# A change to a kernel

A Trainium2 kernel in Tile for eight cores. Each change is traced through the code before it is run; then its result is given, and at the end why.

## The inputs

From the reference program:

~~~python
D_MODEL = 1024
BATCH = 1
SEQ = 256
DEPTH = 2
CHUNK = 64
N_MIXERS = 2
LRU_WIDTH = D_MODEL
LRU_BLOCKS = 8
LRU_BLOCK = LRU_WIDTH // LRU_BLOCKS
CONV_WIDTH = 4
LRU_C = 8.0
FOX_HEADS = 16
FOX_HEAD_DIM = D_MODEL // FOX_HEADS
Q_BLOCK = 2 * CHUNK
D_FF = 7 * D_MODEL // 2
N_EXPERTS = 8
TOP_K = 2
RMS_EPS = 1e-6
N_LRU = (DEPTH + 1) // 2
N_FOX = DEPTH // 2
N_DENSE = (DEPTH + 1) // 2
N_MOE = DEPTH // 2
kernel_name = "hybrid_rglru_fox_moe_trunk"
_drawn_inputs = setup_float32
def setup_float32(seed: int = 0) -> dict:
    key = jax.random.key(0)
    ks = jax.random.split(key, 24)
    f32 = jnp.float32
    nrm = lambda k, shape, s: jax.random.normal(k, shape, f32) * s
    D = D_MODEL
    u = jax.random.uniform(ks[8], (N_LRU, LRU_WIDTH), f32, minval=0.9, maxval=0.999)
    a0 = u ** (1.0 / LRU_C)
    log_lambda = jnp.log(a0) - jnp.log1p(-a0)
    return {
        "x": nrm(ks[0], (BATCH, SEQ, D), 1.0),
        "norm_mix": 1.0 + nrm(ks[1], (DEPTH, D), 0.01),
        "norm_ffn": 1.0 + nrm(ks[2], (DEPTH, D), 0.01),
        "lru_w_in": nrm(ks[3], (N_LRU, D, 2 * LRU_WIDTH), D ** -0.5),
        "lru_conv_w": nrm(ks[4], (N_LRU, CONV_WIDTH, LRU_WIDTH), CONV_WIDTH ** -0.5),
        "lru_conv_b": nrm(ks[5], (N_LRU, LRU_WIDTH), 0.01),
        "lru_w_a": nrm(ks[6], (N_LRU, LRU_BLOCKS, LRU_BLOCK, LRU_BLOCK), LRU_BLOCK ** -0.5),
        "lru_b_a": nrm(ks[7], (N_LRU, LRU_WIDTH), 0.01),
        "lru_w_x": nrm(ks[9], (N_LRU, LRU_BLOCKS, LRU_BLOCK, LRU_BLOCK), LRU_BLOCK ** -0.5),
        "lru_b_x": nrm(ks[10], (N_LRU, LRU_WIDTH), 0.01),
        "lru_log_lambda": log_lambda,
        "lru_w_out": nrm(ks[11], (N_LRU, LRU_WIDTH, D), LRU_WIDTH ** -0.5),
        "fox_w_in": nrm(ks[12], (N_FOX, D, 4 * D + FOX_HEADS), D ** -0.5),
        "fox_b_f": jax.random.uniform(ks[13], (N_FOX, FOX_HEADS), f32, minval=1.0, maxval=6.0),
        "fox_q_gain": 1.0 + nrm(ks[14], (N_FOX, FOX_HEAD_DIM), 0.01),
        "fox_k_gain": 1.0 + nrm(ks[15], (N_FOX, FOX_HEAD_DIM), 0.01),
        "fox_w_out": nrm(ks[16], (N_FOX, D, D), D ** -0.5),
        "ffn_w_gate": nrm(ks[17], (N_DENSE, D, D_FF), D ** -0.5),
        "ffn_w_up": nrm(ks[18], (N_DENSE, D, D_FF), D ** -0.5),
        "ffn_w_down": nrm(ks[19], (N_DENSE, D_FF, D), D_FF ** -0.5),
        "moe_router": nrm(ks[20], (N_MOE, D, N_EXPERTS), D ** -0.5),
        "moe_w_gate": nrm(ks[21], (N_MOE, N_EXPERTS, D, D_FF), D ** -0.5),
        "moe_w_up": nrm(ks[22], (N_MOE, N_EXPERTS, D, D_FF), D ** -0.5),
        "moe_w_down": nrm(ks[23], (N_MOE, N_EXPERTS, D_FF, D), D_FF ** -0.5),
    }
def setup_float32(seed=0):
    import zlib
    import numpy as np
    out = dict(_drawn_inputs(seed))
    spreads = {}
    factors = {'lru_b_a': 8.0, 'lru_b_x': 4.031, 'fox_q_gain': 4.012, 'fox_k_gain': 4.042}
    for name, (base, spread) in spreads.items():
        noise = np.random.default_rng([zlib.crc32(name.encode()), seed]).standard_normal(out[name].shape)
        drawn = base * np.exp(spread * noise) if base else spread * noise
        out[name] = __import__('jax').numpy.asarray(drawn.astype(out[name].dtype))
    for name, factor in factors.items():
        out[name] = (out[name] * factor).astype(out[name].dtype)
    return out
def setup_inputs():
    return {k: jnp.asarray(v).astype(jnp.bfloat16) for k, v in setup_float32(0).items()}
~~~

## The kernel

This version passes the check below. Parts that the changes do not touch are left out, as marked.

~~~python
from concourse import mybir
from concourse.masks import make_identity
import concourse.bass as bass
BF = mybir.dt.bfloat16
F32 = mybir.dt.float32
HF = mybir.dt.float16
ACTF = mybir.ActivationFunctionType
ALU = mybir.AluOpType
AX = mybir.AxisListType
ALLC = ("core_a", "core_b", "hbm")
G = [list(range(8))]
EPS = 1e-6
NEG = -1.0e30
def input_shard_spec():
    return {
# ... lines 16 to 21 left out
        "lru_b_x": (None, ALLC),
        "lru_log_lambda": (None, ALLC),
        "lru_w_out": (None, None, ALLC),
        "fox_w_out": (None, None, ALLC),
# ... lines 26 to 31 stand in the diff
    }
def kernel(tc, ins, outs):
    nc = tc.nc
    S, D, FF, E = 256, 1024, 448, 8
    FT, FP = 4, 112
    bulk_dmas = []
    def bulk(out, in_, depth=2):
        i = nc.sync.dma_start(out=out, in_=in_)
        if len(bulk_dmas) >= depth:
            tc.add_manual_dep(i.ins, bulk_dmas[-depth].ins.name,
                              mybir.DependencyInfo(mybir.DependencyClass.Sync, mybir.DependencyReason.DATA),
# ... lines 43 to 58 stand in the diff
                n = mybir.dt.size(dt)
                for d in shape[1:]:
                    n *= d
                if n <= 512 or name.endswith("_r") or name == "x0s":
                    return ap0.tile(shape, dt, name=name, tag=tag or name)
                if n <= 1056:
                    return p1k.tile(shape, dt, name=name, tag="t1k")
                if n <= 2048:
                    return p2k.tile(shape, dt, name=name, tag="t2k")
                return p4k.tile(shape, dt, name=name, tag="t4k")
        def bank(name, dt=F32, n=512):
            return pp.tile([128, n], dt, name=name, tag="b")
# ... lines 71 to 77 stand in the diff
        q.dma_start(out=prm[16:18, :], in_=ins["norm_ffn"][:, :])
        nc.sync.dma_start(out=prm[18:19, :], in_=ins["norm_mix"][1:2, bass.ds(pid * 128, 128)])
        q.dma_start(out=prm[32:36, :], in_=ins["lru_conv_w"][0])
        for r, nm in ((36, "lru_conv_b"), (37, "lru_b_a"), (38, "lru_b_x"), (39, "lru_log_lambda")):
            q.dma_start(out=prm[r : r + 1, :], in_=ins[nm][:, :])
        for r, nm in ((40, "fox_q_gain"), (41, "fox_k_gain")):
# ... lines 84 to 92 left out
        q.dma_start(out=w_a[:, 1, :], in_=ins["lru_w_x"][0, 0])
        xs = ap.tile([128, 2, 128], BF, name="xs")
        nc.sync.dma_start(out=xs[:], in_=ins["x"][0][:, bass.ds(pid * 128, 128)].rearrange("(n p) d -> p n d", p=128))
        bf2 = cp.tile([128, 2], BF, name="bf2")
# ... lines 97 to 109 stand in the diff
        wqkg = wp.tile([128, 8, 3, 128], BF, name="wqkg")
        wvf = wp.tile([128, 8, 130], BF, name="wvf")
        fw = ins["fox_w_in"][0]
        for j, blk in ((0, 0), (1, 1), (2, 3)):
            bulk(wqkg[:, :, j, :], fw[:, bass.ds(pid * 128 + blk * D, 128)].rearrange("(k p) c -> p k c", p=128))
        bulk(wvf[:, :, 0:128], fw[:, bass.ds(pid * 128 + 2 * D, 128)].rearrange("(k p) c -> p k c", p=128))
# ... lines 116 to 140 stand in the diff
        nc.vector.tensor_copy(pv[:], pps[:, 0:48])
        g_ffn0, g_ffn1, g_mix1 = pv[:, 16:17], pv[:, 17:18], pv[:, 18:19]
        sp = cp.tile([128, 8], F32, name="sp")
# ... lines 144 to 151 stand in the diff
        psp4 = cp.tile([128, 1], F32, name="psp4")
        nc.vector.tensor_scalar(psp4[:], sp[:, 5:6], 4.0, None, ALU.mult)
        hb = cp.tile([128, 2], F32, name="hb")
        nc.vector.tensor_scalar(hb[:], pv[:, 37:39], 0.5, None, ALU.mult)
        qg = cp.tile([128, 1], F32, name="qg")
        nc.vector.tensor_scalar(qg[:], pv[:, 40:41], 0.125, None, ALU.mult)
        def allgather(name, mine, small=None):
            every = ap.tile([128, 8, S], mine.dtype, name=name)
            shared = [every[:]]
            if small is not None:
                sev = ap.tile([128, 8, 2], F32, name=name + "_ss")
                shared.append(sev[:])
            with tc.collective(replica_groups=G, shared_outs=shared, sems=len(shared)) as cc:
                inc = cc.remote_dma_broadcast_einops(every[:], mine, remote_sem=cc.sems[0], repeat="R p f -> S p R f")
                if small is not None:
                    inc2 = cc.remote_dma_broadcast_einops(sev[:], small, remote_sem=cc.sems[1], repeat="R p f -> S p R f")
                cc.wait_inc(cc.sems[0], inc, acquire=[every[:]])
                if small is not None:
                    cc.wait_inc(cc.sems[1], inc2, acquire=[sev[:]])
            if small is None:
                return every
            return every, sev
        epst = cp.tile([128, 1], F32, name="epst")
        nc.vector.memset(epst[:], EPS)
        two = cp.tile([128, 1], F32, name="two")
        nc.vector.memset(two[:], 2.0)
        def rsqrt(out, in_, name):
# ... lines 179 to 193 stand in the diff
            o = ap.tile([128, 2], F32, name=name + "_lso")
            nc.vector.tensor_copy(o[:], ps[:, 0:2])
            return o
# ... lines 197 to 204 stand in the diff
            for n in range(2):
                nc.tensor.matmul(ps[:, n * 128 : n * 128 + 128], lhsT=rb[:, n], rhs=identf[:], start=True, stop=True)
            rs = ap.tile([128, S], F32, name=name + "_rs")
            nc.scalar.copy(rs[:], ps[:, 0:S])
            return rs, rt
        def norms_all(sev, name):
            ss = ap.tile([128, 2], F32, name=name + "_sst")
            nc.vector.tensor_reduce(ss[:], sev[:].rearrange("p r n -> p n r"), AX.X, ALU.add)
            return norms(ss[:], name)
        def finish(name, ps, resid, g):
            xr = ap.tile([128, S], F32, name=name + "_r")
# ... lines 216 to 220 left out
        for hk in range(2):
            tp = bank("tp", BF, 1024)
# ... lines 223 to 226 left out
            src = tp[:].rearrange("p (k t) -> p k t", k=4)
            for kk in range(4):
                k = hk * 4 + kk
                if hk == 0:
                    nc.vector.tensor_scalar(xT[:, k], src[:, kk], pv[:, k : k + 1], None, ALU.mult)
                else:
                    nc.scalar.mul(xT[:, k], src[:, kk], pv[:, k : k + 1])
# ... lines 234 to 240 stand in the diff
        x0s = ap.tile([128, S], F32, name="x0s")
        nc.vector.tensor_copy(x0s[:], tps[:, 0:S])
        yx = bank("yx")
# ... lines 244 to 246 left out
        rs0, _ = norms(ss0[:], "n0")
        xpad = ap.tile([128, S + 4], F32, name="xpad")
        nc.vector.memset(xpad[:, 0:4], 0.0)
        nc.vector.tensor_tensor(xpad[:, 4:], yx[:, S:], rs0[:], ALU.mult)
# ... lines 251 to 257 stand in the diff
            nc.vector.scalar_tensor_tensor(xc[:], xpad[:, 1 + j : 1 + j + S], pv[:, 32 + j : 33 + j], xc[:], ALU.mult, ALU.add)
        xcb = ap.tile([128, S], HF, name="xcb")
        nc.vector.tensor_copy(xcb[:], xc[:])
        gp = bank("gp")
        for j in range(2):
# ... lines 263 to 284 stand in the diff
        nc.vector.tensor_tensor_scan(hs[:], aa[:], bb[:], 0.0, ALU.mult, ALU.add)
        g1 = ap.tile([128, S], HF, name="g1")
        nc.vector.tensor_tensor(g1[:], hs[:], gy[:], ALU.mult)
        g1a = allgather("g1a", g1[:])
        def out_proj(name, w, acts, resid, g):
            ps = bank(name + "_ps")
            for k in range(8):
                nc.tensor.matmul(ps[:, 0:S], lhsT=w[:, k, :], rhs=acts[:, k], start=(k == 0), stop=(k == 7))
            return finish(name, ps[:, 0:S], resid, g)
# ... lines 294 to 296 left out
        for hj in range(2):
            gpt, upt = bank("fg"), bank("fu")
# ... lines 299 to 306 left out
            if hj == 0:
                rs1, _ = norms_all(x1e, "n1")
        af = ap.tile([FP, FT, S], HF, name="af")
        rs1b = rs1[0:FP].unsqueeze(1).broadcast_to([FP, 2, S])
        for hj in range(2):
# ... lines 312 to 318 stand in the diff
        def rs_partials(name, banks, resid, g):
            snd = ap.tile([128, 8, S], HF, name=name + "_snd")
            for i, b in enumerate(banks):
                dst = snd[:, 2 * i : 2 * i + 2].rearrange("p a t -> p (a t)")
                if i % 2 == 0:
                    nc.vector.tensor_copy(dst, b[:])
                else:
                    nc.scalar.copy(dst, b[:])
            rcv = ap.tile([128, 8, S], HF, name=name + "_rcv")
            with tc.collective(replica_groups=G, shared_outs=[rcv[:]], sems=1) as cc:
                (r,) = cc.sems
                inc = cc.remote_dma_broadcast_einops(rcv[:], snd[:], remote_sem=r, rearrange="R p S f -> S p R f")
                cc.wait_inc(r, inc, acquire=[rcv[:]])
            ps = bank(name + "_sum")
            for k in range(8):
                nc.tensor.matmul(ps[:, 0:S], lhsT=ident[:], rhs=rcv[:, k], start=(k == 0), stop=(k == 7))
            if g is None:
                xn = ap.tile([128, S], BF, name=name + "_b")
                nc.vector.tensor_tensor(xn[:], ps[:, 0:S], resid[:], ALU.add)
                return xn
            return finish(name, ps[:, 0:S], resid, g)
        dbanks = []
        for i in range(4):
            b = bank("fd")
            for a in range(2):
                dt = 2 * i + a
                for j in range(FT):
# ... lines 346 to 351 stand in the diff
        for j in range(2):
            for k in range(8):
                nc.tensor.matmul(qk[:, j * S : j * S + S], lhsT=wqkg[:, k, j, :], rhs=x2a[:, k], start=(k == 0), stop=(k == 7))
        rs2, rt = norms_all(x2e, "n2")
# ... lines 356 to 363 left out
        for n in range(2):
            nc.vector.scalar_tensor_tensor(fz[:, n], vf[:, n * S + 128 : n * S + 130], rt[:, n : n + 1], bf2[:], ALU.mult, ALU.add)
        fa = ap.tile([128, 4], F32, name="fa")
# ... lines 367 to 375 stand in the diff
        nc.vector.tensor_copy(lhi[:], lf[:])
        llo = ap.tile([128, 4], BF, name="llo")
        nc.vector.tensor_tensor(llo[:], lf[:], lhi[:], ALU.subtract)
# ... lines 379 to 384 stand in the diff
        nc.vector.tensor_tensor(qk2[:], qks[:], qks[:], ALU.mult)
        qss = bank("qss")
        nc.tensor.matmul(qss[:], lhsT=bones[:], rhs=qk2[:].rearrange("p j t -> p (j t)"), start=True, stop=True)
# ... lines 388 to 398 left out
        for n in range(2):
            for h in range(2):
                nc.vector.tensor_scalar(vz[:, n, h, h * 64 : h * 64 + 64], vf[:, n * S + h * 64 : n * S + h * 64 + 64], rt[:, n : n + 1], None, ALU.mult)
        gs = ap.tile([128, S], F32, name="gs")
# ... lines 403 to 409 stand in the diff
        dg = ap.tile([128, 2, 2, 128], HF, name="dg")
        for qb in range(2):
            sc = bank("sc")
            nk = (qb + 1) * 128
            for h in range(2):
                o = sc[:, h * S : h * S + nk]
                nc.tensor.matmul(o, lhsT=qz[:, h, qb * 128 : qb * 128 + 128], rhs=kn[:, 0:nk], start=True, stop=False)
                for n in range(qb + 1):
                    for hl in range(2):
                        nc.tensor.matmul(o[:, n * 128 : nk], lhsT=lfb[:, hl, n * 2 + h, :], rhs=ucum[:, n, n * 128 : nk], start=False, stop=False)
                nc.tensor.matmul(o[:, qb * 128 : nk], lhsT=ident[:], rhs=cmask[:], start=False, stop=True)
# ... lines 421 to 427 stand in the diff
                nc.vector.tensor_scalar(dg[:, qb, h], ident[:], rsm[:, h : h + 1], None, ALU.mult)
        pT = ap.tile([128, 6, 128], HF, name="pT")
        ptp = [bank("ptp0"), bank("ptp1")]
        slots = [(0, 0, 0), (0, 1, 0), (1, 0, 0), (1, 0, 1), (1, 1, 0), (1, 1, 1)]
        for i, (qb, h, kb) in enumerate(slots):
# ... lines 433 to 438 left out
        for qb in range(2):
            mm = [(i, s) for i, s in enumerate(slots) if s[0] == qb]
            for c, (i, (_, h, kb)) in enumerate(mm):
                nc.tensor.matmul(oT[:, qb * 128 : qb * 128 + 128], lhsT=vz[:, kb, h, :], rhs=pT[:, i], start=(c == 0), stop=(c == len(mm) - 1))
        gsg = ap.tile([128, S], F32, name="gsg")
        nc.vector.tensor_scalar(gth[:], gth[:], 1.0, None, ALU.add)
        nc.vector.reciprocal(gsg[:], gth[:])
# ... lines 446 to 528 stand in the diff
~~~

## The check

Each version is built for the chip and then run in the instruction-level simulator with its race detector on. The run must end, and the outputs must be finite and agree with the reference within bounds. A version can fail by a data race, a semaphore race, a deadlock, NaN or inf, wrong values, a read of memory that it has not written, or a refusal by the build. The simulator fills memory that was never written with NaN and refuses most reads of bytes that still belong to an earlier tile. Tile gives a tile its slot at its first write; tiles of one tag take their slots in the order in which the code first writes them, while other ready work may be reordered; a deadlock over slots is found when the kernel is built.

## Change 1, to the kernel above

~~~diff
--- before.py
+++ after.py
@@ -26,6 +26,7 @@
         "ffn_w_gate": (None, None, ALLC),
         "ffn_w_up": (None, None, ALLC),
         "ffn_w_down": (None, ALLC, None),
+        "moe_router": (None, ALLC, None),
         "moe_w_gate": (None, None, None, ALLC),
         "moe_w_up": (None, None, None, ALLC),
         "moe_w_down": (None, None, ALLC, None),
@@ -43,16 +44,35 @@
                               reason="keep the DMA queue short")
         bulk_dmas.append(i)
         return i
+    from contextlib import ExitStack
+    early = ExitStack()
     with (
         tc.sbuf_pool(name="const", bufs=1) as cp,
-        tc.sbuf_pool(name="act", bufs=1) as ap0,
-        tc.sbuf_pool(name="t1k", bufs=14) as p1k,
-        tc.sbuf_pool(name="t2k", bufs=6) as p2k,
-        tc.sbuf_pool(name="t4k", bufs=8) as p4k,
-        tc.sbuf_pool(name="wts", bufs=1) as wp,
-        tc.sbuf_pool(name="moew", bufs=3) as mw,
+        tc.sbuf_pool(name="moea", bufs=1) as ma,
         tc.psum_pool(name="ps", bufs=8) as pp,
     ):
+        fp = early.enter_context(tc.sbuf_pool(name="ffnw", bufs=1))
+        wp = early.enter_context(tc.sbuf_pool(name="wts", bufs=1))
+        ap0 = early.enter_context(tc.sbuf_pool(name="act", bufs=1))
+        p1k = early.enter_context(tc.sbuf_pool(name="t1k", bufs=10))
+        p2k = early.enter_context(tc.sbuf_pool(name="t2k", bufs=5))
+        p4k = early.enter_context(tc.sbuf_pool(name="t4k", bufs=4))
+        act_state = {"last": None, "pending": None}
+        NOSYNC = mybir.DependencyInfo(mybir.DependencyClass.NoSync, mybir.DependencyReason.DATA)
+        def act(*args, **kw):
+            i = nc.scalar.activation(*args, **kw)
+            if act_state["pending"] is not None:
+                tc.add_manual_dep(i.ins, act_state["pending"].ins.name, NOSYNC, reason="table set")
+                act_state["pending"] = None
+            act_state["last"] = i
+            return i
+        def table(name):
+            p = nc.scalar.preload_act_table_set(name)
+            if act_state["last"] is not None:
+                tc.add_manual_dep(p.ins, act_state["last"].ins.name, NOSYNC, reason="table set")
+            act_state["pending"] = p
+        LNEXP = "natural_log_exp_and_others"
+        table(LNEXP)
         class ap:
             @staticmethod
             def tile(shape, dt, name, tag=None):
@@ -71,7 +91,7 @@
         pid = nc.sync.partition_id()
         xt = ap.tile([128, 2, D], BF, name="xt")
         nc.sync.dma_start(out=xt[:], in_=ins["x"][0].rearrange("(n p) d -> p n d", p=128))
-        prm = cp.tile([48, 128], BF, name="prm")
+        prm = ap0.tile([48, 128], BF, name="prm")
         nc.vector.memset(prm[:], 0.0)
         q = nc.scalar
         q.dma_start(out=prm[0:16, :], in_=ins["norm_mix"][:, :].rearrange("l (k p) -> (l k) p", p=128))
@@ -97,13 +117,13 @@
         nc.sync.dma_start(out=bf2[:], in_=ins["fox_b_f"][:, bass.ds(pid * 2, 2)].partition_broadcast(128) if False else ins["fox_b_f"][:, bass.ds(pid * 2, 2)].broadcast_to([128, 2]))
         wo1 = wp.tile([128, 8, 128], BF, name="wo1")
         bulk(wo1[:], ins["lru_w_out"][0].rearrange("(k p) c -> p k c", p=128))
-        wfg = wp.tile([128, 8, FF], BF, name="wfg")
-        wfu = wp.tile([128, 8, FF], BF, name="wfu")
+        wfg = fp.tile([128, 8, FF], BF, name="wfg")
+        wfu = fp.tile([128, 8, FF], BF, name="wfu")
         for w, nm in ((wfg, "ffn_w_gate"), (wfu, "ffn_w_up")):
             for hk in range(2):
                 bulk(w[:, hk * 4 : hk * 4 + 4, :],
                      ins[nm][0].rearrange("(k p) f -> p k f", p=128)[:, hk * 4 : hk * 4 + 4, :])
-        wfd = wp.tile([FP, FT, D], BF, name="wfd")
+        wfd = fp.tile([FP, FT, D], BF, name="wfd")
         for hk in range(2):
             bulk(wfd[:, hk * 2 : hk * 2 + 2, :],
                  ins["ffn_w_down"][0].rearrange("(k p) f -> p k f", p=FP)[:, hk * 2 : hk * 2 + 2, :])
@@ -116,25 +136,48 @@
         bulk(wvf[:, :, 128:130], fw[:, bass.ds(pid * 2 + 4 * D, 2)].rearrange("(k p) c -> p k c", p=128))
         wo2 = wp.tile([128, 8, 128], BF, name="wo2")
         bulk(wo2[:], ins["fox_w_out"][0].rearrange("(k p) c -> p k c", p=128))
-        wr = wp.tile([128, 8, E], BF, name="wr")
-        bulk(wr[:], ins["moe_router"][0].rearrange("(k p) e -> p k e", p=128))
+        wr = cp.tile([128, E], BF, name="wr")
+        nc.scalar.dma_start(out=wr[:], in_=ins["moe_router"][0])
+        gbc = cp.tile([128, 128], BF, name="gbc")
+        nc.scalar.dma_start(out=gbc[:], in_=ins["norm_ffn"][1:2, :].broadcast_to([128, 128]))
+        WB = 2 * 7168 + 8192
+        def load_expert(pool, e, off):
+            wg = pool.tile([128, 8, FF], BF, name="wg%d" % e, offset=off)
+            wu = pool.tile([128, 8, FF], BF, name="wu%d" % e, offset=off + 7168)
+            wd = pool.tile([128, FT, D], BF, name="wd%d" % e, offset=off + 14336)
+            nc.vector.memset(wd[0:64, 3, :], 0.0)
+            for w, nm in ((wg, "moe_w_gate"), (wu, "moe_w_up")):
+                for hk in range(2):
+                    bulk(w[:, hk * 4 : hk * 4 + 4, :],
+                         ins[nm][0, e].rearrange("(k p) f -> p k f", p=128)[:, hk * 4 : hk * 4 + 4, :])
+            src = ins["moe_w_down"][0, e]
+            bulk(wd[:, 0:3, :], src[0:384, :].rearrange("(k p) f -> p k f", p=128))
+            bulk(wd[64:128, 3, :], src[384:448, :])
+            return wg, wu, wd
+        experts = [load_expert(ma, e, e * WB) for e in range(4)]
         ident = cp.tile([128, 128], BF, name="ident")
         make_identity(nc, ident[:])
-        ones = cp.tile([128, 128], BF, name="ones")
-        nc.vector.memset(ones[:], 1.0 / D)
-        bones = cp.tile([128, 128], BF, name="bones")
+        bones = ap0.tile([128, 128], BF, name="bones")
         nc.vector.memset(bones[:], 0.0)
         for h in range(2):
             nc.vector.memset(bones[h * 64 : h * 64 + 64, h * 64 : h * 64 + 64], 1.0 / 64)
-        ucum = cp.tile([128, 2, S], BF, name="ucum")
+        ucum = ap0.tile([128, 2, S], BF, name="ucum")
         nc.gpsimd.memset(ucum[:], -1.0)
         for n in range(2):
             nc.gpsimd.affine_select(out=ucum[:, n, :], in_=ucum[:, n, :], pattern=[[1, S]], compare_op=ALU.is_ge,
                                     fill=0.0, base=-128 * n, channel_multiplier=-1)
-        cmask = cp.tile([128, 128], BF, name="cmask")
+        cmask = ap0.tile([128, 128], BF, name="cmask")
         nc.gpsimd.memset(cmask[:], 0.0)
         nc.gpsimd.affine_select(out=cmask[:], in_=cmask[:], pattern=[[-1, 128]], compare_op=ALU.is_ge,
                                 fill=NEG, base=0, channel_multiplier=1)
+        one128 = cp.tile([128, 128], BF, name="one128")
+        nc.vector.memset(one128[:], 1.0)
+        ustr = cp.tile([128, 128], BF, name="ustr")
+        nc.gpsimd.memset(ustr[:], 1.0)
+        nc.gpsimd.affine_select(out=ustr[:], in_=ustr[:], pattern=[[1, 128]], compare_op=ALU.is_gt,
+                                fill=0.0, base=0, channel_multiplier=-1)
+        iot = cp.tile([128, 512], HF, name="iot")
+        nc.gpsimd.iota(iot[:], pattern=[[1, 512]], base=0, channel_multiplier=0, allow_small_or_imprecise_dtypes=True)
         pps = bank("pps", BF, 1024)
         nc.tensor.transpose(pps[:, 0:48], prm[:], ident[0:48, 0:48])
         pv = cp.tile([128, 48], F32, name="pv")
@@ -144,8 +187,8 @@
         nc.vector.tensor_scalar(sp[:, 0:1], pv[:, 39:40], -1.0, None, ALU.mult)
         nc.vector.tensor_scalar(sp[:, 1:2], sp[:, 0:1], 0.0, None, ALU.max)
         nc.vector.scalar_tensor_tensor(sp[:, 2:3], sp[:, 0:1], -1.0, sp[:, 0:1], ALU.mult, ALU.min)
-        nc.scalar.activation(sp[:, 3:4], sp[:, 2:3], ACTF.Exp)
-        nc.scalar.activation(sp[:, 4:5], sp[:, 3:4], ACTF.Ln, bias=1.0)
+        act(sp[:, 3:4], sp[:, 2:3], ACTF.Exp)
+        act(sp[:, 4:5], sp[:, 3:4], ACTF.Ln, bias=1.0)
         nc.vector.tensor_tensor(sp[:, 5:6], sp[:, 1:2], sp[:, 4:5], ALU.add)
         nsp4 = cp.tile([128, 1], F32, name="nsp4")
         nc.vector.tensor_scalar(nsp4[:], sp[:, 5:6], -4.0, None, ALU.mult)
@@ -179,15 +222,15 @@
             n = in_.free_size()
             ln = ap.tile([128, n], F32, name=name + "_ln")
             lnv = ln[:]
-            nc.scalar.activation(lnv, in_, ACTF.Ln, bias=epst[:])
-            nc.scalar.activation(out, lnv, ACTF.Exp, scale=-0.5)
+            act(lnv, in_, ACTF.Ln, bias=epst[:])
+            act(out, lnv, ACTF.Exp, scale=-0.5)
         ones1 = cp.tile([128, 1], F32, name="ones1")
         nc.vector.memset(ones1[:], 1.0)
-        identf = cp.tile([128, 128], F32, name="identf")
+        identf = ap0.tile([128, 128], F32, name="identf")
         nc.vector.tensor_copy(identf[:], ident[:])
         def local_ss(xr, name):
             sq = ap.tile([128, S], F32, name=name + "_sq")
-            nc.scalar.activation(sq[:], xr, ACTF.Square)
+            act(sq[:], xr, ACTF.Square)
             ps = bank(name + "_lss")
             for n in range(2):
                 nc.tensor.matmul(ps[:, n : n + 1], lhsT=sq[:, n * 128 : n * 128 + 128], rhs=ones1[:], start=True, stop=True)
@@ -197,8 +240,8 @@
         def norms(ss, name):
             rt = ap.tile([128, 2], F32, name=name + "_rt")
             ln = ap.tile([128, 2], F32, name=name + "_lnt")
-            nc.scalar.activation(ln[:], ss, ACTF.Ln, bias=epst[:], scale=1.0 / D)
-            nc.scalar.activation(rt[:], ln[:], ACTF.Exp, scale=-0.5)
+            act(ln[:], ss, ACTF.Ln, bias=epst[:], scale=1.0 / D)
+            act(rt[:], ln[:], ACTF.Exp, scale=-0.5)
             rb = ap.tile([128, 2, 128], F32, name=name + "_rb")
             nc.vector.tensor_copy(rb[:], rt[:].unsqueeze(2).broadcast_to([128, 2, 128]))
             ps = bank(name + "_rsp")
@@ -234,7 +277,7 @@
         ss0 = ap.tile([128, 2], F32, name="ss0")
         for n in range(2):
             junk = p2k.tile([128, D], BF, name="junk", tag="t2k")
-            nc.scalar.activation(junk[:], xt[:, n], ACTF.Square, accum_out=ss0[:, n : n + 1])
+            act(junk[:], xt[:, n], ACTF.Square, accum_out=ss0[:, n : n + 1])
         tps = bank("tps", BF, 1024)
         for n in range(2):
             nc.tensor.transpose(tps[:, n * 128 : n * 128 + 128], xs[:, n, :], ident[:])
@@ -251,7 +294,7 @@
         yy = ap.tile([128, S], F32, name="yy")
         nc.vector.tensor_tensor(yy[:], yx[:, 0:S], rs0[:], ALU.mult)
         gy = ap.tile([128, S], F32, name="gy")
-        nc.scalar.activation(gy[:], yy[:], ACTF.Gelu_apprx_tanh)
+        act(gy[:], yy[:], ACTF.Gelu_apprx_tanh)
         xc = ap.tile([128, S], F32, name="xc")
         nc.vector.tensor_scalar(xc[:], xpad[:, 1 : 1 + S], pv[:, 32:33], pv[:, 36:37], ALU.mult, ALU.add)
         for j in range(1, 4):
@@ -263,22 +306,23 @@
             nc.tensor.matmul(gp[:, j * S : j * S + S], lhsT=w_a[:, j, :], rhs=xcb[:], start=True, stop=True)
         th = ap.tile([128, 2, S], F32, name="th")
         for j in range(2):
-            nc.scalar.activation(th[:, j], gp[:, j * S : j * S + S], ACTF.Tanh, bias=hb[:, j : j + 1], scale=0.5)
+            act(th[:, j], gp[:, j * S : j * S + S], ACTF.Tanh, bias=hb[:, j : j + 1], scale=0.5)
         tl = ap.tile([128, S], F32, name="tl")
-        nc.scalar.activation(tl[:], th[:, 0], ACTF.Tanh, bias=psp4[:], scale=psp4[:])
+        act(tl[:], th[:, 0], ACTF.Tanh, bias=psp4[:], scale=psp4[:])
+        table(LNEXP)
         aa = ap.tile([128, S], F32, name="aa")
-        nc.scalar.activation(aa[:], th[:, 0], ACTF.Exp, bias=nsp4[:], scale=nsp4[:])
+        act(aa[:], th[:, 0], ACTF.Exp, bias=nsp4[:], scale=nsp4[:])
         gx = ap.tile([128, S], F32, name="gx")
         nc.vector.scalar_tensor_tensor(gx[:], th[:, 1], 1.0, xc[:], ALU.add, ALU.mult)
         nc.vector.tensor_scalar(tl[:], tl[:], 1e-18, None, ALU.max)
         l1 = ap.tile([128, S], F32, name="l1")
-        nc.scalar.activation(l1[:], tl[:], ACTF.Ln)
+        act(l1[:], tl[:], ACTF.Ln)
         l2 = ap.tile([128, S], F32, name="l2")
-        nc.scalar.activation(l2[:], tl[:], ACTF.Ln, scale=2.0, bias=two[:])
+        act(l2[:], tl[:], ACTF.Ln, scale=2.0, bias=two[:])
         lv = ap.tile([128, S], F32, name="lv")
         nc.vector.tensor_tensor(lv[:], l1[:], l2[:], ALU.subtract)
         ml = ap.tile([128, S], F32, name="ml")
-        nc.scalar.activation(ml[:], lv[:], ACTF.Exp, scale=0.5)
+        act(ml[:], lv[:], ACTF.Exp, scale=0.5)
         bb = ap.tile([128, S], F32, name="bb")
         nc.vector.tensor_tensor(bb[:], ml[:], gx[:], ALU.mult)
         hs = ap.tile([128, S], F32, name="hs")
@@ -312,7 +356,7 @@
             z = ap.tile([FP, 2, S], F32, name="z", tag="z%d" % hj)
             nc.vector.tensor_tensor(z[:], gps[hj][0:FP].rearrange("p (j t) -> p j t", j=2), rs1b, ALU.mult)
             sg = ap.tile([FP, 2, S], F32, name="sg", tag="sg%d" % hj)
-            nc.scalar.activation(sg[:], z[:], ACTF.Silu)
+            act(sg[:], z[:], ACTF.Silu)
             u = ap.tile([FP, 2, S], F32, name="u", tag="u%d" % hj)
             nc.vector.tensor_tensor(u[:], ups[hj][0:FP].rearrange("p (j t) -> p j t", j=2), rs1b, ALU.mult)
             nc.vector.tensor_tensor(af[:, hj * 2 : hj * 2 + 2], sg[:], u[:], ALU.mult)
@@ -346,6 +390,7 @@
                     nc.tensor.matmul(b[:, a * S : a * S + S], lhsT=wfd[:, j, dt * 128 : dt * 128 + 128], rhs=af[:, j],
                                      start=(j == 0), stop=(j == FT - 1))
             dbanks.append(b)
+        table(LNEXP)
         x2b, x2q, x2s = rs_partials("x2", dbanks, x1s, g_mix1)
         x2a, x2e = allgather("x2a", x2b[:], x2q[:])
         qk = bank("qk")
@@ -367,9 +412,9 @@
         fzf = fz[:].rearrange("p a b -> p (a b)")
         nc.vector.scalar_tensor_tensor(fa[:], fzf, -1.0, fzf, ALU.mult, ALU.min)
         fe = ap.tile([128, 4], F32, name="fe")
-        nc.scalar.activation(fe[:], fa[:], ACTF.Exp)
+        act(fe[:], fa[:], ACTF.Exp)
         fl = ap.tile([128, 4], F32, name="fl")
-        nc.scalar.activation(fl[:], fe[:], ACTF.Ln, bias=1.0)
+        act(fl[:], fe[:], ACTF.Ln, bias=1.0)
         lf = ap.tile([128, 4], F32, name="lf")
         nc.vector.scalar_tensor_tensor(lf[:], fzf, 0.0, fl[:], ALU.min, ALU.subtract)
         lhi = ap.tile([128, 4], BF, name="lhi")
@@ -379,6 +424,11 @@
         lfb = ap.tile([128, 2, 4, 128], BF, name="lfb")
         nc.vector.tensor_copy(lfb[:, 0], lhi[:].unsqueeze(2).broadcast_to([128, 4, 128]))
         nc.vector.tensor_copy(lfb[:, 1], llo[:].unsqueeze(2).broadcast_to([128, 4, 128]))
+        x2tp = bank("x2tp")
+        for n in range(2):
+            nc.tensor.transpose(x2tp[:, n * 128 : n * 128 + 128], x2s[:, n * 128 : n * 128 + 128], identf[:])
+        x2t = ap0.tile([128, 2, 128], F32, name="x2t")
+        nc.vector.tensor_copy(x2t[:].rearrange("p a b -> p (a b)"), x2tp[:, 0:S])
         qks = ap.tile([128, 2, S], F32, name="qks")
         nc.vector.tensor_tensor(qks[:], qk[:].rearrange("p (j t) -> p j t", j=2), rs2[:].unsqueeze(1).broadcast_to([128, 2, S]), ALU.mult)
         qk2 = ap.tile([128, 2, S], HF, name="qk2")
@@ -403,7 +453,7 @@
         nc.vector.tensor_tensor(gs[:], gT[:, 0:S], rs2[:], ALU.mult)
         nc.vector.tensor_scalar(gs[:], gs[:], -80.0, None, ALU.max)
         gth = ap.tile([128, S], F32, name="gth")
-        nc.scalar.activation(gth[:], gs[:], ACTF.Exp, scale=-1.0)
+        act(gth[:], gs[:], ACTF.Exp, scale=-1.0)
         pr = ap.tile([128, 2, 2, S], HF, name="pr")
         mx = ap.tile([128, 2, 2], F32, name="mx")
         sm = ap.tile([128, 2, 2], F32, name="sm")
@@ -421,7 +471,7 @@
             scv = sc[:].rearrange("p (h k) -> p h k", h=2)[:, :, 0:nk]
             nc.vector.tensor_reduce(mx[:, qb], scv, AX.X, ALU.max, negate=True)
             for h in range(2):
-                nc.scalar.activation(pr[:, qb, h, 0:nk], scv[:, h], ACTF.Exp, bias=mx[:, qb, h : h + 1], accum_out=sm[:, qb, h : h + 1])
+                act(pr[:, qb, h, 0:nk], scv[:, h], ACTF.Exp, bias=mx[:, qb, h : h + 1], accum_out=sm[:, qb, h : h + 1])
             rsm = ap.tile([128, 2], F32, name="rsm", tag="rsm%d" % qb)
             nc.vector.reciprocal(rsm[:], sm[:, qb])
             for h in range(2):
@@ -446,83 +496,200 @@
         og = ap.tile([128, S], HF, name="og")
         nc.vector.tensor_tensor(og[:], oT[:, 0:S], gsg[:], ALU.mult)
         oga = allgather("oga", og[:])
-        x3b, x3q, x3s = out_proj("x3", wo2, oga, x2s, g_ffn1)
-        x3a, x3e = allgather("x3a", x3b[:], x3q[:])
-        rs3, _ = norms_all(x3e, "n3")
-        hn = ap.tile([128, 8, S], HF, name="hn")
+        wrf = cp.tile([128, E], F32, name="wrf")
+        nc.vector.tensor_copy(wrf[:], wr[:])
+        psT = bank("psT")
         for k in range(8):
-            nc.vector.tensor_tensor(hn[:, k], x3a[:, k], rs3[:], ALU.mult)
-        lg = bank("lg")
+            nc.tensor.matmul(psT[:, 0:S], lhsT=wo2[:, k, :], rhs=oga[:, k], start=(k == 0), stop=(k == 7))
+        x3T = ap.tile([128, S], F32, name="x3T")
+        nc.vector.tensor_tensor(x3T[:], psT[:, 0:S], x2s[:], ALU.add)
+        x3gT = ap.tile([128, S], F32, name="x3gT")
+        nc.vector.tensor_scalar(x3gT[:], x3T[:], g_ffn1, None, ALU.mult)
+        sq3 = ap.tile([128, S], F32, name="sq3")
+        act(sq3[:], x3T[:], ACTF.Square)
+        lps = bank("lps")
+        for n in range(2):
+            t = slice(n * 128, n * 128 + 128)
+            nc.tensor.matmul(lps[:, n * 16 : n * 16 + 8], lhsT=x3gT[:, t], rhs=wrf[:], start=True, stop=True)
+            nc.tensor.matmul(lps[:, n * 16 + 8 : n * 16 + 9], lhsT=sq3[:, t], rhs=ones1[:], start=True, stop=True)
+        lsm = cp.tile([128, 2, 9], F32, name="lsm")
+        nc.vector.tensor_copy(lsm[:], lps[:, 0:32].rearrange("p (n c) -> p n c", n=2)[:, :, 0:9])
+        pst = bank("pst")
         for n in range(2):
             for k in range(8):
-                nc.tensor.matmul(lg[:, n * 8 : n * 8 + 8], lhsT=hn[:, k, n * 128 : n * 128 + 128], rhs=wr[:, k, :], start=(k == 0), stop=(k == 7))
-        ls = ap.tile([128, 2, 8], F32, name="ls")
-        nc.vector.tensor_copy(ls[:].rearrange("p a b -> p (a b)"), lg[:, 0:16])
-        m8 = ap.tile([128, 2, 8], F32, name="m8")
+                nc.tensor.matmul(pst[:, n * 128 : n * 128 + 128], lhsT=oga[:, k, n * 128 : n * 128 + 128], rhs=wo2[:, k, :],
+                                 start=(k == 0), stop=(k == 7))
+        x3t = cp.tile([128, 2, 128], F32, name="x3t")
+        nc.vector.tensor_tensor(x3t[:], pst[:, 0:S].rearrange("p (n d) -> p n d", n=2), x2t[:], ALU.add)
+        x3g = ap0.tile([128, 2, 128], BF, name="x3g")
+        nc.vector.tensor_tensor(x3g[:], x3t[:], gbc[:].unsqueeze(1).broadcast_to([128, 2, 128]), ALU.mult)
+        x3a = cp.tile([128, 8, 2, 128], BF, name="x3a")
+        l3a = cp.tile([128, 8, 2, 9], F32, name="l3a")
+        with tc.collective(replica_groups=G, shared_outs=[l3a[:], x3a[:]], sems=2) as cc:
+            inc = cc.remote_dma_broadcast_einops(l3a[:], lsm[:], remote_sem=cc.sems[0], repeat="R p n c -> S p R n c")
+            inc2 = cc.remote_dma_broadcast_einops(x3a[:], x3g[:], remote_sem=cc.sems[1], repeat="R p n d -> S p R n d")
+            cc.wait_inc(cc.sems[0], inc, acquire=[l3a[:]])
+            cc.wait_inc(cc.sems[1], inc2, acquire=[x3a[:]])
+        lgs = cp.tile([128, 2, 9], F32, name="lgs")
+        nc.vector.tensor_reduce(lgs[:], l3a[:].rearrange("p r n c -> p n c r"), AX.X, ALU.add)
+        lnt3 = cp.tile([128, 2], F32, name="lnt3")
+        act(lnt3[:], lgs[:, :, 8], ACTF.Ln, bias=epst[:], scale=1.0 / D)
+        rt3 = cp.tile([128, 2], F32, name="rt3")
+        act(rt3[:], lnt3[:], ACTF.Exp, scale=-0.5)
+        ls = cp.tile([128, 2, 8], F32, name="ls")
+        nc.vector.tensor_tensor(ls[:], lgs[:, :, 0:8], rt3[:].unsqueeze(2).broadcast_to([128, 2, 8]), ALU.mult)
+        m8 = cp.tile([128, 2, 8], F32, name="m8")
+        i8 = cp.tile([128, 2, 8], mybir.dt.uint32, name="i8")
         for n in range(2):
             nc.vector.max(m8[:, n], ls[:, n])
-        dv = ap.tile([128, 2], F32, name="dv")
-        nc.vector.tensor_tensor(dv[:], m8[:, :, 0], m8[:, :, 1], ALU.subtract)
-        th2 = ap.tile([128, 2], F32, name="th2")
-        nc.scalar.activation(th2[:], dv[:], ACTF.Exp, scale=-1.0)
-        w12 = ap.tile([128, 2, 2], F32, name="w12")
-        t21 = ap.tile([128, 2], F32, name="t21")
+            nc.vector.max_index(i8[:, n], m8[:, n], ls[:, n])
+        i8f = cp.tile([128, 2, 2], F32, name="i8f")
+        nc.vector.tensor_copy(i8f[:], i8[:, :, 0:2])
+        M12 = cp.tile([128, 2, 2, 8], F32, name="M12")
+        for n in range(2):
+            nc.vector.tensor_tensor(M12[:, n], iot[:, 0:8].unsqueeze(1).broadcast_to([128, 2, 8]),
+                                    i8f[:, n].unsqueeze(2).broadcast_to([128, 2, 8]), ALU.is_equal)
+        M = cp.tile([128, 2, 8], BF, name="M")
+        nc.vector.tensor_tensor(M[:], M12[:, :, 0], M12[:, :, 1], ALU.add)
+        rps = bank("rps")
+        nc.tensor.matmul(rps[:, 0:8], lhsT=ustr[:], rhs=M[:, 0], start=True, stop=True)
+        nc.tensor.matmul(rps[:, 8:16], lhsT=one128[:], rhs=M[:, 0], start=True, stop=False)
+        nc.tensor.matmul(rps[:, 8:16], lhsT=ustr[:], rhs=M[:, 1], start=False, stop=True)
+        nc.tensor.matmul(rps[:, 16:24], lhsT=one128[:], rhs=M[:, 0], start=True, stop=False)
+        nc.tensor.matmul(rps[:, 16:24], lhsT=one128[:], rhs=M[:, 1], start=False, stop=True)
+        rk = cp.tile([128, 3, 8], F32, name="rk")
+        nc.vector.tensor_copy(rk[:].rearrange("p a b -> p (a b)"), rps[:, 0:24])
+        no = cp.tile([128, 2, 8], F32, name="no")
+        nc.vector.tensor_scalar(no[:, 0], rk[:, 2], 1.0, None, ALU.max)
+        incl = cp.tile([128, 8], F32, name="incl")
+        nc.vector.tensor_tensor_scan(incl[:], one128[:, 0:8], rk[:, 2], 0.0, ALU.mult, ALU.add)
+        nc.vector.tensor_tensor(no[:, 1], incl[:], rk[:, 2], ALU.subtract)
+        noi = cp.tile([1, 16], mybir.dt.int32, name="noi")
+        nc.vector.tensor_copy(noi[:], no[0:1].rearrange("p a b -> p (a b)"))
+        rkp = cp.tile([128, 2, 8], F32, name="rkp")
+        nc.vector.scalar_tensor_tensor(rkp[:], rk[:, 0:2], 1000.0, M[:], ALU.add, ALU.mult)
+        nc.vector.tensor_scalar(rkp[:], rkp[:], -1000.0, None, ALU.add)
+        dv = cp.tile([128, 2], F32, name="dv")
+        nc.vector.tensor_tensor(dv[:], m8[:, :, 1], m8[:, :, 0], ALU.subtract)
+        th2 = cp.tile([128, 2], F32, name="th2")
+        act(th2[:], dv[:], ACTF.Exp)
+        table("silu_and_others")
+        t21 = cp.tile([128, 2], F32, name="t21")
         nc.vector.tensor_scalar(t21[:], th2[:], 1.0, None, ALU.add)
+        w12 = cp.tile([128, 2, 2], F32, name="w12")
         nc.vector.reciprocal(w12[:, :, 0], t21[:])
         nc.vector.tensor_tensor(w12[:, :, 1], w12[:, :, 0], th2[:], ALU.mult)
-        cb = ap.tile([128, 2, 8], BF, name="cb")
-        for n in range(2):
-            c2 = ap.tile([128, 2, 8], F32, name="c2", tag="c2%d" % n)
-            for j in range(2):
-                nc.vector.tensor_scalar(c2[:, j], ls[:, n], m8[:, n, j : j + 1], w12[:, n, j : j + 1], ALU.is_equal, ALU.mult)
-            nc.vector.tensor_tensor(cb[:, n], c2[:, 0], c2[:, 1], ALU.add)
-        cbb = ap.tile([128, 8, S], BF, name="cbb")
-        cbx = ap.tile([128, 2, 8, 128], BF, name="cbx")
-        for n in range(2):
-            nc.vector.tensor_copy(cbx[:, n], cb[:, n].unsqueeze(2).broadcast_to([128, 8, 128]))
-        for i in range(4):
-            b = bank("cbp")
-            for a in range(2):
+        sl = cp.tile([128, 2, 8], F32, name="sl")
+        nc.vector.tensor_tensor(sl[:], rk[:, 0:2], no[:, 1:2].broadcast_to([128, 2, 8]), ALU.add)
+        slm = cp.tile([128, 2, 2, 8], F32, name="slm")
+        nc.vector.tensor_tensor(slm[:], M12[:], sl[:].unsqueeze(2).broadcast_to([128, 2, 2, 8]), ALU.mult)
+        s12 = cp.tile([128, 2, 2], F32, name="s12")
+        nc.vector.tensor_reduce(s12[:], slm[:], AX.X, ALU.add)
+        CT = cp.tile([128, 2, 512], BF, name="CT", tag="am1")
+        ct2 = cp.tile([128, 512], BF, name="ct2", tag="msg1")
+        for n in range(2):
+            nc.gpsimd.tensor_scalar(CT[:, n], iot[:], s12[:, n, 0:1], w12[:, n, 0:1], ALU.is_equal, ALU.mult)
+            nc.gpsimd.tensor_scalar(ct2[:], iot[:], s12[:, n, 1:2], w12[:, n, 1:2], ALU.is_equal, ALU.mult)
+            nc.gpsimd.tensor_tensor(CT[:, n], CT[:, n], ct2[:], ALU.add)
+        cps = bank("cps", BF, 1024)
+        for sb in range(4):
+            for n in range(2):
+                nc.tensor.transpose(cps[:, sb * S + n * 128 : sb * S + n * 128 + 128], CT[:, n, sb * 128 : sb * 128 + 128], ident[:])
+        C = cp.tile([128, 4, S], BF, name="C")
+        nc.vector.tensor_copy(C[:].rearrange("p a b -> p (a b)"), cps[:])
+        def regs_of(eng, lo, n, lo_val, hi_val):
+            rr = [eng.alloc_register("r%s%d" % (eng.engine.name, lo + i)) for i in range(n)]
+            eng.load(rr, noi[0:1, lo : lo + n])
+            return [eng.snap(r, min_val=lo_val, max_val=hi_val) for r in rr]
+        nval = regs_of(nc.tensor, 0, 8, 1, 256)
+        offv = {nc.vector: regs_of(nc.vector, 8, 8, 0, 512), nc.scalar: regs_of(nc.scalar, 8, 8, 0, 512)}
+        srs = [nc.tensor.shape_register(e) for e in range(8)]
+        for e in range(8):
+            nc.tensor.move_shape([srs[e]], [[(1, nval[e])]])
+        early.close()
+        with tc.sbuf_pool(name="moeb", bufs=1, reuse_waits="tile") as mb:
+            experts += [load_expert(mb, e, (e - 4) * WB) for e in range(4, 8)]
+            ypk = ma.tile([128, 8, 768], BF, name="ypk", offset=0)
+            Pes, hgs, ams, sgs = [None] * 8, [None] * 8, [None] * 8, {}
+            def onehot(e):
+                Pe = cp.tile([128, 2, S], BF, name="Pe", tag="Pe%d" % (e % 2))
                 for n in range(2):
-                    nc.tensor.matmul(b[:, a * S + n * 128 : a * S + n * 128 + 128], lhsT=cbx[:, n, 2 * i + a, :], rhs=ident[:], start=True, stop=True)
-            nc.vector.tensor_copy(cbb[:, 2 * i : 2 * i + 2].rearrange("p a t -> p (a t)"), b[:])
-        obanks = [bank("ob%d" % i) for i in range(4)]
-        for e in range(E):
-            wg = mw.tile([128, 8, FF], BF, name="wg")
-            wu = mw.tile([128, 8, FF], BF, name="wu")
-            wd = mw.tile([FP, FT, D], BF, name="wd")
-            bulk(wg[:], ins["moe_w_gate"][0, e].rearrange("(k p) f -> p k f", p=128))
-            bulk(wu[:], ins["moe_w_up"][0, e].rearrange("(k p) f -> p k f", p=128))
-            bulk(wd[:], ins["moe_w_down"][0, e].rearrange("(k p) f -> p k f", p=FP))
-            am = ap.tile([FP, FT, S], HF, name="am", tag="am%d" % (e % 2))
-            for hj in range(2):
-                gpt, upt = bank("mg"), bank("mu")
-                for dst, w in ((gpt, wg), (upt, wu)):
-                    for jj in range(2):
-                        j = hj * 2 + jj
-                        for k in range(8):
-                            nc.tensor.matmul(dst[0:FP, jj * S : jj * S + S], lhsT=w[:, k, j * FP : j * FP + FP], rhs=hn[:, k],
-                                             start=(k == 0), stop=(k == 7))
-                sg = ap.tile([FP, 2, S], BF, name="msg", tag="msg%d" % hj)
-                nc.scalar.activation(sg[:].rearrange("p a t -> p (a t)"), gpt[0:FP], ACTF.Silu)
-                sc2 = ap.tile([FP, 2, S], BF, name="msc", tag="msc%d" % hj)
-                nc.gpsimd.tensor_tensor(sc2[:], sg[:], cbb[0:FP, e : e + 1].broadcast_to([FP, 2, S]), ALU.mult)
-                nc.vector.tensor_tensor(am[:, hj * 2 : hj * 2 + 2], upt[0:FP].rearrange("p (j t) -> p j t", j=2), sc2[:], ALU.mult)
-            for i in range(4):
-                for a in range(2):
-                    dt = 2 * i + a
-                    for j in range(FT):
-                        nc.tensor.matmul(obanks[i][:, a * S : a * S + S], lhsT=wd[:, j, dt * 128 : dt * 128 + 128], rhs=am[:, j],
-                                         start=(e == 0 and j == 0 and a == 0), stop=(e == E - 1 and j == FT - 1), skip_group_check=True)
-        yb = rs_partials("y", obanks, x3s, None)
-        ya = allgather("ya", yb[:])
-        yo = ap.tile([128, 2, D], BF, name="yo")
-        for n in range(2):
-            tp = bank("otp", BF, 1024)
-            for k in range(8):
-                nc.tensor.transpose(tp[:, k * 128 : k * 128 + 128], ya[:, k, n * 128 : n * 128 + 128], ident[:])
-            if n == 0:
-                nc.vector.tensor_copy(yo[:, n], tp[:])
-            else:
-                nc.scalar.copy(yo[:, n], tp[:])
-            nc.sync.dma_start(out=outs[0][0, n * 128 : n * 128 + 128, :], in_=yo[:, n])
+                    nc.vector.tensor_scalar(Pe[:, n], iot[:, 0:S], rkp[:, n, e : e + 1], rt3[:, n : n + 1], ALU.is_equal, ALU.mult)
+                Pes[e] = Pe
+            def gather(e):
+                hg = cp.tile([128, 8, S], BF, name="hg", tag="hg%d" % (e % 2))
+                for i in range(4):
+                    b = bank("gb")
+                    for kk in range(2):
+                        k = 2 * i + kk
+                        for n in range(2):
+                            nc.tensor.matmul(b[:, kk * S : kk * S + S].shape_from_register(srs[e]), lhsT=x3a[:, k, n, :],
+                                             rhs=Pes[e][:, n, :].shape_from_register(srs[e]), start=(n == 0), stop=(n == 1))
+                    dst = hg[:, 2 * i : 2 * i + 2].rearrange("p a t -> p (a t)")
+                    if i % 2 == 0:
+                        nc.vector.tensor_copy(dst, b[:])
+                    else:
+                        nc.scalar.copy(dst, b[:])
+                hgs[e] = hg
+            FO = (0, 128, 256, 320)
+            def gate_up(e):
+                wg, wu, _ = experts[e]
+                am = cp.tile([128, FT, S], BF, name="am", tag="am%d" % (e % 2))
+                for hj in range(2):
+                    gpt, upt = bank("mg"), bank("mu")
+                    for dst, w in ((gpt, wg), (upt, wu)):
+                        for jj in range(2):
+                            f0 = FO[hj * 2 + jj]
+                            for k in range(8):
+                                nc.tensor.matmul(dst[:, jj * S : jj * S + S].shape_from_register(srs[e]), lhsT=w[:, k, f0 : f0 + 128],
+                                                 rhs=hgs[e][:, k, :].shape_from_register(srs[e]), start=(k == 0), stop=(k == 7))
+                    sg = cp.tile([128, 512], BF, name="msg", tag="msg%d" % hj)
+                    act(sg[:], gpt[:], ACTF.Silu)
+                    nc.vector.tensor_tensor(am[:, hj * 2 : hj * 2 + 2].rearrange("p a t -> p (a t)"), upt[:], sg[:], ALU.mult)
+                ams[e] = am
+            def down(e):
+                wd = experts[e][2]
+                for i in range(4):
+                    b = bank("ob")
+                    for a in range(2):
+                        dt = 2 * i + a
+                        for j in range(FT):
+                            nc.tensor.matmul(b[:, a * S : a * S + S].shape_from_register(srs[e]), lhsT=wd[:, j, dt * 128 : dt * 128 + 128],
+                                             rhs=ams[e][:, j, :].shape_from_register(srs[e]), start=(j == 0), stop=(j == FT - 1))
+                    src = b[:].rearrange("p (a t) -> p a t", a=2)
+                    if i % 2 == 0:
+                        nc.vector.tensor_copy(ypk[:, 2 * i : 2 * i + 2, bass.ds(offv[nc.vector][e], S)], src)
+                    else:
+                        nc.scalar.copy(ypk[:, 2 * i : 2 * i + 2, bass.ds(offv[nc.scalar][e], S)], src)
+            onehot(0)
+            gather(0)
+            for e in range(8):
+                if e + 1 < 8:
+                    onehot(e + 1)
+                    gather(e + 1)
+                gate_up(e)
+                down(e)
+            rcv = ma.tile([128, 8, 512], BF, name="rcv", offset=WB)
+            with tc.collective(replica_groups=G, shared_outs=[rcv[:]], sems=1) as cc:
+                inc = cc.remote_dma_broadcast_einops(rcv[:], ypk[:, :, 0:512], remote_sem=cc.sems[0], rearrange="R p S f -> S p R f")
+                cc.wait_inc(cc.sems[0], inc, acquire=[rcv[:]])
+            tsp = bank("tsp")
+            for sb in range(4):
+                for r in range(8):
+                    nc.tensor.matmul(tsp[:, sb * 128 : sb * 128 + 128], lhsT=rcv[:, r, sb * 128 : sb * 128 + 128], rhs=ident[:],
+                                     start=(r == 0), stop=(r == 7))
+            tsb = cp.tile([128, 4, 128], BF, name="tsb", tag="msg0")
+            nc.vector.tensor_copy(tsb[:, 0:2].rearrange("p a d -> p (a d)"), tsp[:, 0:256])
+            nc.scalar.copy(tsb[:, 2:4].rearrange("p a d -> p (a d)"), tsp[:, 256:512])
+            fps = bank("fps")
+            for n in range(2):
+                for sb in range(4):
+                    nc.tensor.matmul(fps[:, n * 128 : n * 128 + 128], lhsT=C[:, sb, n * 128 : n * 128 + 128], rhs=tsb[:, sb, :],
+                                     start=(sb == 0), stop=(sb == 3))
+            yo = cp.tile([128, 2, 128], BF, name="yo")
+            nc.vector.tensor_tensor(yo[:], fps[:, 0:S].rearrange("p (n d) -> p n d", n=2), x3t[:], ALU.add)
+            ya = ma.tile([128, 2, 8, 128], BF, name="ya", offset=2 * WB)
+            with tc.collective(replica_groups=G, shared_outs=[ya[:]], sems=1) as cc:
+                inc = cc.remote_dma_broadcast_einops(ya[:], yo[:], remote_sem=cc.sems[0], repeat="R p n d -> S p n R d")
+                cc.wait_inc(cc.sems[0], inc, acquire=[ya[:]])
+            nc.sync.dma_start(out=outs[0][0].rearrange("(n p) d -> p n d", p=128), in_=ya[:].rearrange("p n r d -> p n (r d)"))
~~~

### Trace

1. The diff, hunk by hunk.
 - Spec: adds `moe_router` with its middle axis sharded.
 - Pools: new `moea`. Early pools move to an ExitStack, and t1k, t2k, t4k go to 10, 5, 4 slots. `act` and `table` add NoSync edges.
 - Constants: `prm`, `bones`, `ucum`, `cmask`, `identf` move to `ap0`. `wfg`, `wfu`, `wfd` move to `fp`. `wr` becomes `[128, E]`. `gbc`, `one128`, `ustr`, `iot` are new.
 - Experts 0 to 3 are preloaded at offsets of `WB`.
 - Activation calls go through `act`, with table preloads placed by hand.
 - `x2tp`/`x2t` are new: a transposed residual.
 - Tail: local logits and `l3a`/`x3a` gathers, ranks, slot matrix `CT`/`C`, registers, `early.close()`, pool `moeb`, packed expert loops with shape registers, `ypk`, `rcv`, `ya`, one output DMA.

2. Router and spec. Each core holds 128 rows of `moe_router`, so `ins["moe_router"][0]` is `[128, 8]` and matches `wr`. The logits `lhsT=x3gT[:, t], rhs=wrf[:]` are partial over 128 features. `tensor_reduce(lgs[:], ... "p n c r")` sums the eight cores, and column 8 sums the squares. The factor `rt3` then scales the logits. The values close.

3. Expert layout. `WB` = 2*7168 + 8192 = 22528 bytes, so four experts take 90112 bytes. `FO = (0, 128, 256, 320)` makes the fourth block features 320 to 447. Its first 64 rows repeat 320 to 383. `nc.vector.memset(wd[0:64, 3, :], 0.0)` zeroes those in the down product, and `wd[64:128, 3, :]` gets 384 to 447. No feature is counted twice.

4. Could the smaller pools deadlock? In the recurrent part the t1k order includes `n0_rb`, `n0_rs`, `xpad`, `yy`, `gy`, `xc`, `tl`, `aa`, `gx`, `l1`, then `l2`. That is the eleventh, and `n0_rb` has been consumed by the transposing matmuls. Next, `lv`, `ml`, `bb`, `hs` find `n0_rs`, `xpad`, `yy` and `l1` released, since slots come from a free pool. `gy` stays until `g1`, but needs no reuse. For t2k, `z0, sg0, u0, af, z1` fill five; `sg1` takes a slot of hj 0 whose readers precede it. No cycle is visible.

5. Space. `ma` 88 KiB, `fp` 22 KiB, p1k about 10.3, p2k 10, p4k 16, `wp` about 17 with an unseen part, and `cp` about 24. `ap0` is made of tiles of at most 1 KiB, roughly 10. The estimate is about 197 KiB against the roughly 208 usable stated by the Trainium skill's SBUF page. Some tiles are left out, so an exact total cannot be formed; no overflow is shown.

6. Tiles that outlive `early.close()`. The later code reads `x3a`, `iot`, `rkp`, `rt3`, `C`, `x3t`, `ident`, all allocated from `cp`. `x3g` and `oga` have their last readers before the close. `moeb` covers old bytes, with `reuse_waits="tile"`. No late read of an early tile is found.

7. Overlays in `ma`. `ypk` is 8*768*2 = 12288 bytes at offset 0, over `wg0` and part of `wu0`, but below `wd0` at 14336. Its first write is in `down(0)`, after `gate_up(0)` consumed both. `rcv` sits at `WB` over `wg1` and `wu1`, and is declared in `shared_outs`. These close.

8. Ranks and slots. `ustr` keeps 1 where column > partition, so `rps[:, 0:8]` counts earlier tokens. The second half adds all of the first via `one128`. Counts sum to 512. The first-mm matmuls of later groups in `rps` clear bits only, and the earlier groups are already complete, so the data stays. `no[:, 0]` is max(count, 1), giving `nval`; `no[:, 1]` is the exclusive prefix, giving `offv`. Tags: `CT` and `am` are both 2048 bytes, `ct2` and `msg` both 1024. `tsb` is 1024 under `msg0`. All agree.

9. Packed output. Expert e writes 256 columns at its offset, and e+1 overwrites from offset + count. With the last offset at most 512, the end is at most 768, the width of `ypk`. Columns 0 to 511 finish with valid data, because each count is at most 256 and each expert's tail is overwritten by the next one's start. The vector and scalar copies split the feature blocks, and Tile keeps the overwrites of each block in traced order. Mathematically the tails are discarded.

10. What are those tails made of? In `gather(e)` the writes are `b[:, kk * S : kk * S + S].shape_from_register(srs[e])`, where `move_shape([srs[e]], [[(1, nval[e])]])` sets `nval[e]` columns. For a count of 64, expert 0 writes bank columns 0 to 63 and 256 to 319. Columns 64 to 255 and 320 to 511 are not written under tile `gb`. Next comes `nc.vector.tensor_copy(dst, b[:])`, which reads all 512 columns. On i = 1 `nc.scalar.copy(dst, b[:])` does the same.

11. Does any line fill the rest? There is no memset of `b` between `bank("gb")` and the copy. `start=(n == 0)` is no cover: the Trainium skill's PSUM page states that `first_mm` clears has_written bits, not data, and unwritten bytes keep old data. The slot comes from the eight-slot tag `b`, used by `cps`, `rps`, `pst` and many others. The bytes past the count therefore still hold an earlier tile's data.

12. Could all counts be 256, leaving no tail? Top 2 of 256 tokens gives 512 assignments over eight experts, a mean of 64, so at most two experts can reach 256. Whatever the routing, most experts leave a tail, and the full read occurs in every copy for them.

13. Does harmlessness of the value matter? `hgs[e][:, k, :].shape_from_register(srs[e])` reads only valid columns, so tails do not reach results. The check, however, refuses the read itself, not the use. The same form recurs in `act(sg[:], gpt[:], ACTF.Silu)`, in the `upt[:]` product and in `down`, where `src = b[:]`. The first meeting is the first partial expert's gather.

14. Remaining places. `rcv` is summed over eight sources and `C` weights the slots back per token, added to `x3t`. `ya` is assembled by core, and its final DMA maps `(r d)` to the feature axis. No fault is found there. Whether register allocation or shape registers meet a builder limit is not shown.

15. Weighing. The layout and arithmetic hold together. The one fault is the full-bank read after register-shortened matmul writes, present on every schedule. The doubt is whether the simulator attributes a slot's bytes per byte written or per tile at the first write; by the stated rule about bytes of an earlier tile, the forecast is a refused read in `gather`.

Verdict before the run: it reads memory that it has not written, or goes out of bounds (chance of passing: 40 in 100).

### Result

The version read memory that it had not written, or went out of bounds.

~~~text
concourse.bass_interp.WorkerFailure: Worker process crashed during simulation: 1 (exit code 1), 2 (exit code 1), 3 (exit code 1), 4 (exit code 1), 5 (exit code 1), 6 (exit code 1), 8 (exit code 1)
Worker 1 raised RuntimeError: Attempt to read data for psum tensor gb_1008 (id: 37) accessed memory that's potentially conflicting with
- yx_303 (line 90, id: 5)
- fu_455 (line 90, id: 14)
- ptp0_725 (line 90, 
~~~

## Trying a fix

Steps 10 to 13 found it: `gb_1008` (id: 37) is the gather bank read past its count. `yx_303` (id: 5), `fu_455` (id: 14) and `ptp0_725` are former owners of such bytes; the list is cut. Every register-shortened bank needs its whole width written first.

~~~diff
--- before.py
+++ after.py
@@ -621,4 +621,5 @@
                 for i in range(4):
                     b = bank("gb")
+                    nc.vector.memset(b[:], 0.0)
                     for kk in range(2):
                         k = 2 * i + kk
@@ -638,4 +639,6 @@
                 for hj in range(2):
                     gpt, upt = bank("mg"), bank("mu")
+                    nc.vector.memset(gpt[:], 0.0)
+                    nc.vector.memset(upt[:], 0.0)
                     for dst, w in ((gpt, wg), (upt, wu)):
                         for jj in range(2):
@@ -652,4 +655,5 @@
                 for i in range(4):
                     b = bank("ob")
+                    nc.vector.memset(b[:], 0.0)
                     for a in range(2):
                         dt = 2 * i + a
~~~

Each `gb`, `mg`, `mu` and `ob` bank is fully written under its own tile before the shortened matmuls, and `start=True` overwrites only the columns they write. The tails become zero, stay zero through `Silu` and the product, and are overwritten in `ypk`. No space is added. The slot's first write moves to the vector engine, without a visible cycle. A race or precision fault behind the first refusal remains the main risk. Chance of passing: 72 in 100.

The patched version passed the check.

The pass confirms that a full write under each tile ends the refused read; no hunk ran alone, and the patched version was not run on a chip. It only quiets the check: outputs depended on no tail. It adds 96 vector memsets, and matmuls wait for them, but keeps the packed design. "are overwritten in `ypk`" is not true of every tail: the last, from column 512, is never sent. "Every register-shortened bank needs its whole width written first" is too strict: only the columns that are read must have been written under the tile.

## Why change 1 failed

The deciding rule is the stated check: most reads of bytes that still belong to an earlier tile, those of these copies among them, are refused, whatever becomes of the value. Before the change every expert matmul had the full width of 256 columns, so two of them filled all columns of each bank on the partitions later read.

By the code, a chip would not be harmed through this read: matmuls stream only the valid columns of `hgs` and `ams`, each part of a `ypk` tail below column 512 is overwritten by later experts, and columns from 512 on are not sent. Not run on a chip.

The trace in hindsight. The forecast was right. Steps 10 and 11 decided it; step 12 made it certain for most experts. Step 5 is false in one term: "`cp` about 24". The printed `cp` tiles of 192 bytes and more already sum to 26880 bytes, 26.25 KiB; the verdict did not rest on it. That step also rested on left-out tiles. The doubt in step 15, how slot bytes are attributed, is settled: the simulator refuses the read although part of the tile had been written. The run reached simulation, so space, slots and register allocation passed the build, closing the doubts of steps 4, 5 and 14. The patched version keeps the full reads of step 13, on filled banks.

To carry over. When matmul writes are shortened by a shape register, compare the columns written with the columns each evacuation reads, and look for a write under the same tile of every column before it is read. A whole-bank write gives that; a read cut to the written columns needs none.
